# A change to a kernel

A Trainium2 kernel in raw Bass. Each change is traced through the code before it is run; then its result is given, and at the end why.

## The inputs

From the reference program:

~~~python
D_MODEL = 2048
BATCH = 1
SEQ = 256
DEPTH = 1
DEC_BATCH = 8
DEC_SEQ = 1
PAST_LEN = 2048
PAGE_SIZE = 128
HEAD_DIM = 64
D_INNER = 2 * D_MODEL
N_HEADS = D_INNER // HEAD_DIM
N_GROUPS = 8
D_STATE = 128
CONV_K = 4
CONV_DIM = D_INNER + 2 * N_GROUPS * D_STATE
CHUNK = 128
D_POOL = D_MODEL
POOL_WINDOWS = (2, 4, 8, 16)
POOL_GROUPS = len(POOL_WINDOWS)
POOL_GC = D_POOL // POOL_GROUPS
POOL_BUF = max(POOL_WINDOWS) - 1
D_FF = 5504
FFN_K = 3
D_IN_TOTAL = D_INNER + CONV_DIM + N_HEADS + D_POOL + 2 * D_MODEL
IN_SPLITS = (D_INNER, D_INNER + CONV_DIM, D_INNER + CONV_DIM + N_HEADS,
             D_INNER + CONV_DIM + N_HEADS + D_POOL)
ALPHA = (2 * DEPTH) ** 0.25
BETA = (8 * DEPTH) ** -0.25
LN_EPS = 1e-5
RMS_EPS = 1e-5
kernel_name = "ssd_pool_gated_hybrid_deepnorm_step"
~~~

The reference program's inputs, by name, type and shape:

~~~text
x_prompt: float32 [1, 256, 2048]
x_sample: float32 [8, 1, 2048]
state_ssm: float32 [1, 8, 64, 64, 128]
state_ssd_conv: float32 [1, 8, 3, 6144]
state_pool: float32 [1, 8, 15, 2048]
state_ffn_conv: float32 [1, 8, 2, 11008]
w_in: float32 [1, 2048, 16448]
b_gate: float32 [1, 4096]
conv_w: float32 [1, 4, 6144]
conv_b: float32 [1, 6144]
dt_bias: float32 [1, 64]
a_log: float32 [1, 64]
d_skip: float32 [1, 64]
ssd_norm_w: float32 [1, 4096]
w_ssd_branch: float32 [1, 4096, 2048]
w_pool: float32 [1, 4, 512, 512]
pool_scale: float32 [1, 2048]
w_out: float32 [1, 2048, 2048]
ln1_g: float32 [1, 2048]
ln1_b: float32 [1, 2048]
w_up: float32 [1, 2048, 11008]
ffn_conv_w: float32 [1, 3, 11008]
ffn_conv_b: float32 [1, 11008]
w_down: float32 [1, 5504, 2048]
ln2_g: float32 [1, 2048]
ln2_b: float32 [1, 2048]
~~~

## The kernel

This version passes the check below. Parts that the changes do not touch are left out, as marked.

~~~python
from contextlib import ExitStack
import numpy as np
import concourse.bass as bass
from concourse import mybir
F32 = mybir.dt.float32
F32R = mybir.dt.float32r
ACT = mybir.ActivationFunctionType
ALU = mybir.AluOpType
AX_X = mybir.AxisListType.X
P = 128
D_MODEL = 2048
SEQ = 256
NS = 8
T = SEQ + NS
D_INNER = 2 * D_MODEL
HEAD_DIM = 64
N_HEADS = D_INNER // HEAD_DIM
G = 8
D_STATE = 128
CONV_K = 4
CHUNK = 128
WINDOWS = (2, 4, 8, 16)
POOL_BUF = max(WINDOWS) - 1
D_FF = 5504
FFN_K = 3
ALPHA = 2.0 ** 0.25
EPS = 1e-5
KT = D_MODEL // P
GT = D_INNER // G // P
HG = N_HEADS // G
JF = D_FF // P
CT = 2 + GT
UW = CONV_K - 1 + SEQ + NS * CONV_K
CVW = UW - (CONV_K - 1)
PW = 16 + T
FW = FFN_K - 1 + SEQ + NS * FFN_K
FCW = FW - (FFN_K - 1)
HT = 8
RING = 4
EW = 2 * NS + 2 + CHUNK
C_CONV = 0
C_NORM = C_CONV + G * CT * 5
C_GATE = C_NORM + G * GT
C_PSC = C_GATE + 2 * KT
C_LN = C_PSC + KT
C_FC = C_LN + 4 * KT
C_HEAD = C_FC + JF * 2 * 4
N_PAR = C_HEAD + 3
K_ID, K_TRI, K_LOW, K_ONE, K_E = 0, P, 2 * P, 3 * P, 4 * P
K_MASK = K_E + GT * P
K_RC = K_MASK + G
N_CON = K_RC + 16
def wait(e, sem, value):
    if not (isinstance(value, int) and value <= 0):
        e.wait_ge(sem, value)
def bass_hybrid_layer(nc, A, O):
    ctx = ExitStack()
    with ctx:
        def sem(name):
            return ctx.enter_context(nc.semaphore(name))
        place = [(nc.sbuf_base + 63) // 64 * 64]
        def sb(name, shape, dt=F32):
            offset = place[0]
            place[0] += (int(np.prod(shape)) * 4 + 31) // 32 * 32
            assert place[0] <= nc.sbuf_usable_end, (name, place[0], nc.sbuf_usable_end)
            return nc.alloc_sbuf_tensor_at(name, [P, *shape], dt, offset=offset).ap()
# ... lines 67 to 119 left out
        place[0] = staging
        pa = sb("pool_a", [4, 16 + SEQ])
        pb = sb("pool_b", [4, 16 + SEQ])
        pp = sb("pooled", [4, T])
        assert place[0] <= scb_at
# ... lines 125 to 152 left out
        acc = [ctx.enter_context(nc.psum_tensor(f"acc{i}", [P, 512], F32)) for i in range(4)]
        seg_b, tp_b, yd_b, misc = (ctx.enter_context(nc.psum_tensor(n, [P, 512], F32))
                                   for n in ("seg", "turned", "y_heads", "misc"))
        raw_landed = [sem(f"raw_landed{i}") for i in range(RING)]
        hi_ready, lo_ready, half_used = sem("hi_ready"), sem("lo_ready"), sem("half_used")
        acc_act, acc_dve = sem("acc_act"), sem("acc_dve")
        con_in, par_in, scb_in, x_in = sem("con_in"), sem("par_in"), sem("scb_in"), [sem(f"x_in{i}") for i in range(4)]
        spb_in, sfb_in = sem("spb_in"), sem("sfb_in")
# ... lines 161 to 172 left out
        pool_step, snew, ty_ready, red_done = sem("pool_step"), sem("snew"), sem("ty_ready"), sem("red_done")
        dve_step = sem("dve_step")
        vsq_ready, ssq_mm, ms_ready, std_ready = sem("vsq_ready"), sem("ssq_mm"), sem("ms_ready"), sem("std_ready")
        rstd_ready, y3_ready, yhi_ready, ylo_ready = sem("rstd_ready"), sem("y3_ready"), sem("yhi_ready"), sem("ylo_ready")
# ... lines 177 to 190 left out
        FIRST_HALF = 2
        PLAIN = [("s", i) for i in range(CT)] + [("z", i) for i in range(GT)] + [("p", 0), ("p", 1)]
        WITH_W = PLAIN[:CT] + [("w", i) for i in range(GT)] + PLAIN[CT:]
        ALL = WITH_W
        DT_DONE, DT_TOK, DT_ACT = 20, 21, 6
        ACT_POOL, ACT_GATE, ACT_UP = 12 * G + 4, 12 * G + KT, 12 * G + KT + 2 * KT
        DVE_OUT, DVE_DOWN = GT * GT * G, GT * GT * G + KT
        Q_EARLY, Q_TAIL, Q_POOL, Q_GATE, Q_OUT, Q_UP, Q_DOWN = 62, 64, 66, 66, 82, 90, 133
        DOWN_TILES = [8, 7, 7, 7, 7, 7]
        N_HALVES = 4 * (Q_DOWN + 24) + 2
        def q_of(g, lag):
            return 8 * g - 2 if lag else 0
        def slots(lag):
            off, out = FIRST_HALF, []
            for kind, i in ALL:
                if kind == "w" and not lag:
                    out.append((kind, i, None))
                else:
                    out.append((kind, i, off))
                    off += 2
            return out
        def prompt_and_rows(u, s):
            return u[:, s, CONV_K - 1 + SEQ:UW].rearrange("p (b f) -> p b f", f=CONV_K)
# ... lines 214 to 219 left out
        def ln_column(n, bias, m):
            at = C_LN + 2 * KT * n + KT * bias + m
            return par[:, at:at + 1]
        def window_sums(e, i, a, b, signal, count):
            src, width = poolu[:, 4 * i:4 * i + 4, 0:16 + SEQ], 1
            while width < WINDOWS[i]:
                dst, lo = (b if src is a else a), 2 * width - 1
                e.tensor_tensor(dst[:, :, lo:16 + SEQ], src[:, :, lo:16 + SEQ],
                                src[:, :, lo - width:16 + SEQ - width], ALU.add).then_inc(signal, 1)
                e.wait_ge(signal, count())
                src, width = dst, 2 * width
            return src
        block = ctx.enter_context(nc.Block())
        @block.sync
        def _(sp):
            def load(src, q, off, tiles=HT):
                wait(sp, lo_ready, 4 * q + off - RING + 1)
                sp.dma_start(raw[:, off % RING, 0:tiles * P], src).then_inc(raw_landed[off % RING], 16)
            def slab(src, q, off):
                load(src[:, 0:HT * P], q, off)
                load(src[:, HT * P:2 * HT * P], q, off + 1)
            def iteration(g, lag):
                q = q_of(g, lag)
                for kind, i, off in slots(lag):
                    if kind == "w":
                        if lag:
                            slab(A["w_branch"][g - 1, i], q, off)
                    else:
                        slab(A["w_in"][g, {"s": 0, "z": CT, "p": CT + GT}[kind] + i], q, off)
# ... lines 249 to 261 left out
            for i in range(4):
                slab(A["w_pool"][i], Q_POOL, 2 + 2 * i)
            with sp.Fori(1, KT // 2) as i:
                for j in range(4):
# ... lines 266 to 284 left out
        def _(pool):
            def load_state(g, i):
                slot, turn = i % 2, 2 * g + i // 2
                wait(pool, st_out[slot], 16 * turn)
                wait(pool, ty_ready, 4 * g + i - 1)
                pool.dma_start(st[:, slot].rearrange("p b t n -> p (b t n)"),
                               A["state"][g, i]).then_inc(st_in[slot], 16)
            def iteration(g, lag):
                wait(pool, conv_done, 24 * g)
# ... lines 294 to 301 left out
                for u in range(4):
                    wait(pool, bc_mm, 4 * g)
                    wait(pool, seg_mm, 4 * g + u)
                    pool.tensor_tensor(diag, tri.unsqueeze(1).to_broadcast([P, 4, P]),
                                       tok[:, 2 + u // 2, bass.ds(HG * g + 4 * (u % 2), 4)].unsqueeze(2)
                                       .to_broadcast([P, 4, P]), ALU.mult).then_inc(t_ready, 1)
                pool.wait_ge(acc_act, 12 * g + CT)
                pool.wait_ge(ubuf_ready, g + 1)
                pool.tensor_copy(cpo[:, g], u6[:, :, SEQ:SEQ + 3])
# ... lines 311 to 360 left out
            added = iter(range(1, 5))
            assert window_sums(pool, 3, qa, qb, widest_sum, lambda: next(added)) is qb
            pool.wait_ge(pool_rows, 2)
            pool.dma_start(O["pool_s"], spb).then_inc(pool_out, 16)
            pool.dma_start(O["pool_p"], ppo).then_inc(pool_out, 16)
            def sum_rows(base):
                with pool.Fori(0, KT) as m:
                    pool.wait_ge(res_ready, base + m + 1)
                    pool.wait_ge(rsum_done, base + base // KT + m + 1)
                    pool.tensor_tensor(rsum, rsum, res[:, m], ALU.add).then_inc(rsum_done, 1)
            sum_rows(0)
# ... lines 372 to 377 left out
            def low_of_odd(m):
                pool.wait_ge(x1hi_ready, m + 1)
                pool.tensor_tensor(x1lo[:, m], res[:, m], x1hi[:, m].bitcast(F32), ALU.subtract).then_inc(x1lo_odd, 1)
            def odd_tiles(n):
                pool.wait_ge(lnr_ready, n + 1)
                for m in range(1, KT, 2):
                    pool.tensor_tensor(res[:, m], res[:, m], lnr[:, 3], ALU.mult).then_inc(odd_normed, 1)
                    if n == 0 and m >= 5:
                        low_of_odd(m - 4)
                if n == 0:
                    for m in (KT - 3, KT - 1):
                        low_of_odd(m)
# ... lines 390 to 392 left out
            with pool.Fori(0, JF) as j:
# ... lines 394 to 396 left out
                pool.tensor_copy(uf_rows[:, :, :, 0:2], sfb[:, j]).then_inc(fbuf_ready, 1)
                pool.wait_ge(acc_act, ACT_UP + 2 * j + 2)
                pool.wait_ge(fbuf_ready, j + 1)
                pool.tensor_copy(fpo[:, j], uf[:, :, SEQ:SEQ + 2])
# ... lines 401 to 409 left out
        def _(pe):
            def half(q, off, tiles, hi, lo, bank_wait=None, tile_wait=None):
                slot = off % RING
                pe.wait_ge(lo_ready, 4 * q + off + 1)
                for n, (bank, k, first, last) in enumerate(tiles):
# ... lines 415 to 422 left out
                    ins = pe.matmul(out, w_lo, hi[:, k], start=False, stop=last)
                ins.then_inc(half_used, 1)
            def slab(q, off, bank, hi, lo, bank_wait, tile_wait=None):
                half(q, off, [(bank, k, k == 0, False) for k in range(HT)], hi, lo, bank_wait, tile_wait)
                half(q, off + 1, [(bank, HT + k, False, k == HT - 1) for k in range(HT)], hi, lo, None, tile_wait)
            def slab_of_4(q, off, banks, hi, lo, bank_wait):
                for h in range(2):
                    half(q, off + h, [(banks[2 * h + n // 4], n % 4, n % 4 == 0, n % 4 == 3) for n in range(HT)],
                         hi, lo, lambda n, h=h: bank_wait(2 * h + n // 4))
            def branch(q, off, i, before, first_wait):
                def bank_wait(r):
                    if i == 0:
                        first_wait(r)
                    else:
                        pe.wait_ge(acc_dve, before + 4 * (i - 1) + r + 1)
                return bank_wait
            for c in range(4):
# ... lines 440 to 447 left out
                if c % 2 == 1:
                    ins.then_inc(half_used, 1)
            def dt_products():
                pe.wait_ge(con_in, 16)
                pe.wait_ge(dt_dve, DT_DONE)
                for n, row in enumerate((0, 0, 1, 1)):
                    ins = pe.transpose(seg_b[:, 64 * n:64 * n + 64], dts[0:64, row, P * (n % 2):P * (n % 2 + 1)],
                                       ident[0:64, 0:64])
                ins.then_inc(dt_mm, 1)
                pe.wait_ge(dt_dve, DT_TOK)
                da = tok[:, 2:4, :].rearrange("p c h -> p (c h)")
                pe.matmul(tp_b[:, 0:P], tri, da, start=True, stop=True)
                pe.matmul(tp_b[:, P:2 * P], ones, da, start=True, stop=True)
                pe.matmul(yd_b[0:64, 0:P], tok[:, 3, :], tri, start=True, stop=True).then_inc(dt_mm, 1)
            def per_channel(g):
                pe.wait_ge(exr_ready, g + 1)
                wait(pe, yo_read, g)
                wait(pe, ms_ready, g)
                for t in range(GT):
                    bank = (tp_b, misc)[t // 2]
                    ins = pe.matmul(bank[:, EW * (t % 2):EW * (t % 2 + 1)], con[:, K_E + P * t:K_E + P * (t + 1)],
                                    exg, start=True, stop=True)
                ins.then_inc(exp_mm, 1)
            def square_sum(turn):
                pe.wait_ge(vsq_ready, turn)
                pe.wait_ge(st1_ready, turn)
                pe.matmul(misc[:, 0:T], ones, rs[:, 1], start=True, stop=True).then_inc(ssq_mm, 1)
            def decay(g, u):
                pe.wait_ge(t_ready, 4 * g + u + 1)
                wait(pe, dec_ready, 4 * g + u)
                if u == 0:
                    wait(pe, yd_read, 8 * g)
                pe.matmul(seg_b[:, :], low, diag_f, start=True, stop=True).then_inc(seg_mm, 1)
            def rows(g, i):
                pe.wait_ge(dg_ready, 4 * g + i + 1)
                wait(pe, bc_ready, 4 * g + i)
                if i == 0:
                    wait(pe, yd_read, 8 * g)
                pe.matmul(yd_b[:, :], ones, diag_f, start=True, stop=True).then_inc(bc_mm, 1)
            def cb(g):
                pe.wait_ge(xbc_ready, 2 * g + 1)
                pe.wait_ge(exps_ready, 2 * g + 2)
                wait(pe, ms_ready, g)
                for c in range(2):
                    part = slice(c * P, (c + 1) * P)
                    pe.matmul(misc[:, part], xbc[:, 0, part], xbc[:, 1, part], start=True, stop=True)
                for c in range(2):
                    ins = pe.transpose(misc[:, (2 + c) * P:(3 + c) * P], xbc[:, 0, c * P:(c + 1) * P], ident)
                ins.then_inc(cb_mm, 1)
            def x_turned(g, c):
                pe.wait_ge(xbc_ready, 2 * g + 2)
                pe.wait_ge(exps_ready, 2 * g + 2)
                if c:
                    pe.wait_ge(xdt_ready, 4 * g + 2)
                for t in range(GT):
                    ins = pe.transpose(tp_b[:, t * P:(t + 1) * P], xbc[:, 2 + t, c * P:(c + 1) * P], ident)
                ins.then_inc(xt_mm, 1)
            def state(g, c):
                pe.wait_ge(xdt_ready, 4 * g + 2 * c + 2)
                pe.wait_ge(btok_ready, g + 1)
                pe.wait_ge(cbm_ready, g + 1)
                if c:
                    pe.wait_ge(s0_ready, g + 1)
                pe.matmul(misc[:, :], btok[:, c], xde[:, c], start=True, stop=True).then_inc(st_mm, 1)
            def y_heads(g, c):
                pe.wait_ge(m_ready, 4 * g + 2 * c + 2)
                pe.wait_ge(xdt_ready, 4 * g + 2 * c + 2)
                pe.wait_ge(bc_ready, 4 * g + 4)
                if c:
                    pe.wait_ge(yd_read, 8 * g + 4)
                for t in range(GT):
                    bank = (yd_b, seg_b)[t // 2]
                    ins = pe.matmul(bank[:, 256 * (t % 2):256 * (t % 2 + 1)], xdt[:, c, t * P:(t + 1) * P],
                                    dec[:, 2 * c + t // 2, 2 * (t % 2):2 * (t % 2) + 2].rearrange("p h i -> p (h i)"),
                                    start=True, stop=True)
                ins.then_inc(yd_mm, 1)
            def y_state(g):
                pe.wait_ge(s0_ready, g + 1)
                pe.wait_ge(xdt_ready, 4 * g + 4)
                for t in range(GT):
                    ins = pe.matmul(tp_b[:, t * P:(t + 1) * P], s0[:, t * P:(t + 1) * P], xbc[:, 1, P:2 * P],
                                    start=True, stop=True)
                ins.then_inc(yo_mm, 1)
            def iteration(g, lag):
                q = q_of(g, lag)
                seen = 0
                for kind, i, off in slots(lag):
                    if kind == "w":
                        if lag:
                            if i == 0:
                                pe.wait_ge(ylo_ready, g)
                            slab_of_4(q, off, [(2 + r) % 4 for r in range(4)], yhi, ylo,
                                      branch(q, off, i, GT * GT * (g - 1),
                                             lambda r: pe.wait_ge(acc_act, 12 * g + 3 + r)))
                    else:
                        if kind == "z" and lag:
                            free = (acc_dve, GT * GT * (g - 1) + 13 + i)
                        else:
                            free = (acc_act, 12 * g - 3 + seen)
                        slab(q, off, seen % 4, xhi, xlo, lambda n: wait(pe, *free))
                        seen += 1
# ... lines 549 to 561 left out
                    elif kind == "z":
                        if i == 0:
                            state(g, 0)
                        elif i == 1:
                            y_heads(g, 0)
                        elif i == 2:
                            state(g, 1)
                            y_heads(g, 1)
                        else:
# ... lines 571 to 576 left out
            for j in range(4):
                slab(Q_EARLY, 2 + 2 * j, j, xhi, xlo, lambda n, j=j: pe.wait_ge(acc_act, 12 * G + j - 3))
                if j == 1:
                    square_sum(G)
            pe.wait_ge(ylo_ready, G)
            for i in range(GT):
                slab_of_4(Q_TAIL, 2 + 2 * i, range(4), yhi, ylo,
                          branch(None, None, i, GT * GT * (G - 1), lambda r: pe.wait_ge(acc_act, 12 * G + 1 + r)))
            for i in range(4):
                pe.wait_ge(plo_ready, i + 1)
                slab_of_4(Q_POOL, 2 + 2 * i, range(4), phi[:, i % 2], plo[i % 2],
                          (lambda r: pe.wait_ge(acc_dve, DVE_OUT - 3 + r)) if i == 0 else
                          (lambda r, i=i: pe.wait_ge(acc_act, ACT_POOL + 4 * i - 3 + r)))
            with pe.Fori(1, KT // 2) as i:
                for j in range(4):
                    slab(Q_GATE + 2 * i, 2 + 2 * j, j, xhi, xlo,
                         lambda n, j=j: pe.wait_ge(acc_act, ACT_GATE + 4 * i + j - 3))
            def out_bank(i, j):
                pe.wait_ge(acc_act, ACT_UP + j - 3)
                pe.wait_ge(acc_dve, DVE_OUT + 4 * i + j - 3)
            with pe.Fori(0, KT // 4) as i:
# ... lines 598 to 601 left out
            def layer_norm(n):
                pe.wait_ge(rsum_done, (n + 1) * (KT + 1))
                pe.matmul(seg_b[:, 0:T], ones, rsum, start=True, stop=True).then_inc(mean_mm, 1)
                for c in range(4):
                    pe.wait_ge(sq_ready, 4 * n + c + 1)
                    for t in range(4):
                        ins = pe.matmul(tp_b[:, 0:T], ones, lsq[:, c % 2, t], start=c + t == 0, stop=c + t == 6)
                    ins.then_inc(sq_mm, 1)
            layer_norm(0)
            def up(j, tile_wait=None):
                for w in range(2):
                    slab(Q_UP + j, 2 + 2 * w, w, x1hi, x1lo, lambda n: pe.wait_ge(acc_act, ACT_UP + 2 * j + w - 1),
                         None if w else tile_wait)
            up(0, lambda k: pe.wait_ge((x1lo_even, x1lo_odd)[k % 2], k // 2 + 1))
            with pe.Fori(1, JF) as j:
                up(j)
            pe.wait_ge(acc_act, ACT_UP + 2 * JF)
            with pe.Fori(0, KT // 4) as i:
                for j in range(4):
# ... lines 621 to 630 left out
        def _(act):
            def split(q, off, tiles=HT):
                slot = off % RING
                act.wait_ge(raw_landed[slot], 16 * (q + off // RING + 1))
                wait(act, half_used, 4 * q + off - RING + 1)
                part = slice(0, tiles * P)
                act.activation(whi[:, slot, part], raw[:, slot, part], ACT.Copy).then_inc(hi_ready, 1)
            def slab_done(q, off):
                split(q, off + RING)
                act.wait_ge(half_used, 4 * q + off + 2)
            split(0, 0)
            split(0, 1)
# ... lines 643 to 653 left out
            act.activation(exr[0:64, NS:2 * NS], dts[0:64, 1, SEQ:T], ACT.Exp).then_inc(dt_act, 1)
            act.wait_ge(dt_mm, 2)
            act.activation(exr[0:64, 2 * NS + 2:EW], yd_b[0:64, 0:P], ACT.Exp).then_inc(dt_act, 1)
            act.wait_ge(dt_dve, DT_TOK + 2)
            act.activation(ctot.rearrange("p c h -> p (c h)"), tp_b[:, P:2 * P], ACT.Exp).then_inc(dt_act, 1)
            act.activation(fe.rearrange("p c h -> p (c h)"), fe.rearrange("p c h -> p (c h)"), ACT.Exp).then_inc(dt_act, 1)
            def iteration(g, lag):
                q = q_of(g, lag)
                seen = 0
                for kind, i, off in slots(lag):
                    if off is not None:
                        slab_done(q, off)
                    if kind == "s":
                        bank = acc[seen % 4]
                        if i == 0:
                            wait(act, conv_done, 24 * g)
                            wait(act, ust_done, g)
                        act.activation(u6[:, i, CONV_K - 1:CONV_K - 1 + SEQ], bank[:, 0:SEQ], ACT.Copy)
                        act.activation(u_rows[:, i, :, CONV_K - 1], bank[:, SEQ:T], ACT.Copy).then_inc(acc_act, 1)
                        seen += 1
                        split(q, off + RING + 1)
                        if i == 4:
                            act.wait_ge(exp_mm, g + 1)
                            wait(act, ty_ready, 4 * g)
                            wait(act, vsq_ready, g)
                            for h, part in enumerate((tp_b, misc)):
                                act.activation(exps[:, 2 * h:2 * h + 2], part[:, 0:2 * EW].rearrange(
                                    "p (t e) -> p t e", t=2), ACT.Copy).then_inc(exps_ready, 1)
                        if i == 3 and lag:
                            act.wait_ge(ms_ready, g)
                            act.activation(rs[:, 1], rs[:, 0], ACT.Sqrt).then_inc(std_ready, 1)
                        if i >= 2:
                            u = i - 2
                            act.wait_ge(seg_mm, 4 * g + u + 1)
                            act.activation(dec[:, u].rearrange("p h i -> p (h i)"), seg_b[:, :],
                                           ACT.Exp).then_inc(dec_ready, 1)
                        if i == 4 and lag:
                            act.wait_ge(y3_ready, 4 * g)
                            act.activation(yhi, y3, ACT.Copy).then_inc(yhi_ready, 1)
                        if i == 5:
                            for part, steps in ((slice(0, 2), 8), (slice(2, CT), 24)):
                                act.wait_ge(conv_done, 24 * g + steps)
                                act.activation(xbc[:, part], xbc[:, part], ACT.Silu).then_inc(xbc_ready, 1)
                    elif kind == "w":
                        if lag:
                            split(q, off + RING + 1)
                        act.wait_ge(bc_mm, 4 * g + i + 1)
                        wait(act, ty_ready, 4 * g)
                        act.activation(bc_f[:, i], yd_b[:, :], ACT.Copy).then_inc(bc_ready, 1)
                        if i == 1:
                            act.wait_ge(cb_mm, g + 1)
                            act.wait_ge(cbm_ready, g + 1)
                            act.activation(btok.rearrange("p c n -> p (c n)"), misc[:, 2 * P:4 * P],
                                           ACT.Copy).then_inc(btok_ready, 1)
                    elif kind == "z":
                        wait(act, vsq_ready, g)
                        act.activation(zs[:, i], acc[seen % 4][:, 0:T], ACT.Silu).then_inc(acc_act, 1)
                        seen += 1
                        split(q, off + RING + 1)
                        if i == 0:
                            act.wait_ge(st_mm, 2 * g + 1)
                            wait(act, st1_ready, g)
                            act.activation(s0, misc[:, :], ACT.Copy).then_inc(s0_ready, 1)
                        elif i < 3:
                            c = i - 1
                            act.wait_ge(yd_mm, 2 * g + i)
                            wait(act, y3_ready, 4 * g)
                            for b, bank in enumerate((yd_b, seg_b)):
                                for h in range(2):
                                    rows = slice(64 * h, 64 * h + 64)
                                    act.activation(yt[rows, 2 * b:2 * b + 2, c * P:(c + 1) * P],
                                                   bank[rows, :].rearrange("p (t h i) -> p t h i", t=2, h=2)[:, :, h],
                                                   ACT.Copy).then_inc(yd_read, 1)
                    else:
                        act.activation(poolu[:, 2 * g + i, 16:PW], acc[seen % 4][:, 0:T], ACT.Copy).then_inc(acc_act, 1)
                        seen += 1
                        split(q, off + RING + 1)
            iteration(0, False)
            with act.Fori(1, G) as g:
                iteration(g, True)
            def gate(q, i, j):
                slab_done(q, 2 + 2 * j)
                if i is not None:
                    act.wait_ge(mx_step, 4 * i + 2 * (j // 2) + 1)
                act.activation(sg[:, j], acc[j][:, 0:T], ACT.Sigmoid,
                               bias=par[:, bass.ds(C_GATE + (0 if i is None else 4 * i) + j, 1)]).then_inc(acc_act, 1)
                split(q, 2 + 2 * j + RING + 1)
            def high_of_mix(m, a):
                act.wait_ge(mx_ready, m + 1)
                act.activation(mhi[:, m], mx[:, a, 0], ACT.Copy).then_inc(mhi_ready, 1)
            for j in range(4):
                if j == 2:
                    act.wait_ge(ms_ready, G)
                    act.activation(rs[:, 1], rs[:, 0], ACT.Sqrt).then_inc(std_ready, 1)
                elif j == 3:
                    act.wait_ge(y3_ready, 4 * G)
                    act.activation(yhi, y3, ACT.Copy).then_inc(yhi_ready, 1)
                gate(Q_EARLY, None, j)
            def round_pooled(i):
                act.wait_ge(pooled, i + 1)
                wait(act, half_used, 4 * Q_POOL + 2 + 2 * (i - 1))
                act.activation(phi[:, i % 2], pp, ACT.Copy).then_inc(phi_ready, 1)
            for i in range(GT):
                for h in range(2):
                    split(Q_TAIL, 2 + 2 * i + h + RING)
                if i in (1, 2):
                    round_pooled(i - 1)
            for i in range(4):
                for h in range(2):
                    split(Q_POOL, 2 + 2 * i + h + RING)
                    act.wait_ge(half_used, 4 * Q_POOL + 3 + 2 * i + h)
                    for r in range(2 * h, 2 * h + 2):
                        m = 4 * i + r
                        act.activation(yb[:, m], acc[r][:, 0:T], ACT.Copy,
                                       scale=par[:, C_PSC + m:C_PSC + m + 1]).then_inc(acc_act, 1)
                if i < 2:
                    round_pooled(i + 2)
            act.wait_ge(conv_out, 32)
            for m in range(2):
                high_of_mix(m, m)
            with act.Fori(1, KT // 2) as i:
                for j in range(4):
                    gate(Q_GATE + 2 * i, i, j)
                    if j % 2:
                        high_of_mix(2 * i + j // 2, j // 2)
            with act.Fori(0, KT // 4) as i:
                for n in range(8):
                    split(Q_OUT + 2 * i, 2 + n + RING)
            def layer_norm(n):
                for c in range(4):
                    act.wait_ge(rc_ready, 4 * n + c + 1)
                    wait(act, sq_mm, 4 * n + c - 1)
                    act.activation(lsq[:, c % 2], res[:, 4 * c:4 * c + 4], ACT.Square).then_inc(sq_ready, 1)
                act.wait_ge(var_ready, n + 1)
                act.activation(lnr[:, 2], lnr[:, 1], ACT.Sqrt).then_inc(lnstd, 1)
            def weigh_odd(n, m):
                act.wait_ge(odd_normed, (KT * n + m + 1) // 2)
                act.activation(res[:, m], res[:, m], ACT.Identity, bias=ln_column(n, 1, m),
                               scale=ln_column(n, 0, m)).then_inc(y_odd, 1)
            layer_norm(0)
            act.wait_ge(pool_out, 32)
            for m in range(KT):
                if m % 2:
                    weigh_odd(0, m)
                    act.wait_ge(y_odd, m // 2 + 1)
                    act.activation(x1hi[:, m], res[:, m], ACT.Copy).then_inc(x1hi_ready, 1)
                else:
                    act.wait_ge(even_normed, m // 2 + 1)
                    act.activation(x1hi[:, m], res[:, m], ACT.Identity, bias=ln_column(0, 1, m)).then_inc(x1hi_ready, 1)
            def gated_high(j):
                act.wait_ge(fh_ready, 2 * j + 2)
                act.activation(hhi[:, j], hh, ACT.Copy).then_inc(fhi_ready, 1)
            def up(j, first):
                for w in range(2):
                    q, off = Q_UP + j, 2 + 2 * w
                    split(q, off + RING)
                    if w:
                        act.wait_ge(fconv, 6 * j + 4)
                        act.activation(fc[:, 0], fc[:, 0], ACT.Silu).then_inc(fsilu, 1)
                    act.wait_ge(half_used, 4 * q + off + 2)
                    wait(act, fconv, 6 * j - 2 + 3 * w)
                    act.wait_ge(fst_done, j + 1)
                    act.activation(uf[:, w, FFN_K - 1:FFN_K - 1 + SEQ], acc[w][:, 0:SEQ], ACT.Copy)
                    act.activation(uf[:, w, FFN_K - 1 + SEQ:FW].rearrange("p (b f) -> p b f", f=FFN_K)[:, :, FFN_K - 1],
                                   acc[w][:, SEQ:T], ACT.Copy).then_inc(acc_act, 1)
                    split(q, off + RING + 1)
                    if not first and not w:
                        gated_high(j - 1)
            up(0, True)
            with act.Fori(1, JF) as j:
                up(j, False)
            gated_high(JF - 1)
            def down(i, last):
                for j in range(4):
                    for n in range(6):
                        if not (last and j == 3 and n >= 2):
                            split(Q_DOWN + 6 * i, 2 + 6 * j + n + RING, DOWN_TILES[(n + RING) % 6])
            with act.Fori(0, KT // 4 - 1) as i:
                down(i, False)
            down(KT // 4 - 1, True)
            layer_norm(1)
            for m in range(1, KT, 2):
                weigh_odd(1, m)
        @block.vector
        def _(dve):
            def split(q, off, tiles=HT):
                slot = off % RING
                dve.wait_ge(hi_ready, 4 * q + off + 1)
                part = slice(0, tiles * P)
                dve.tensor_tensor(wlo[:, slot, part], raw[:, slot, part], whi[:, slot, part].bitcast(F32),
                                  ALU.subtract).then_inc(lo_ready, 1)
            def head(row):
                return dts[0:64, row]
            chain = [0]
            def then(ins):
                ins.then_inc(dt_dve, 1)
                chain[0] += 1
                dve.wait_ge(dt_dve, chain[0])
            dve.memset(poolu[:, :, 0:16], 0.0)
            dve.memset(u6[:, :, 0:CONV_K - 1], 0.0).then_inc(zeroed, 1)
            split(0, 0)
            split(0, 1)
            for c in range(4):
                part = slice(4 * c, 4 * c + 4)
                dve.wait_ge(xhi_ready, c + 1)
                dve.tensor_tensor(xlo[:, part], ya[:, part], xhi[:, part].bitcast(F32),
                                  ALU.subtract).then_inc(xlo_ready, 1)
# ... lines 861 to 864 left out
            then(dve.memset(exr, 0.0))
            dve.wait_ge(half_used, 2)
            dve.wait_ge(par_in, 16)
            then(dve.tensor_scalar(head(2), misc[0:64, 0:T], par[0:64, C_HEAD:C_HEAD + 1], None, ALU.add))
# ... lines 869 to 898 left out
            then(dve.tensor_copy(exr[0:64, 2 * NS:2 * NS + 2],
                                 par[0:64, C_HEAD + 2:C_HEAD + 3].to_broadcast([64, 2])))
            state = {"n": 0, "base": 0}
            def step():
                state["n"] += 1
                return state["base"] + state["n"]
            def convolve(g, tiles, done):
                for k in range(CONV_K):
                    for s in tiles:
                        u, x = u6[:, s, k:k + CVW], xbc[:, s]
                        tap = conv_w[:, g, s, k:k + 1]
                        if k == 0:
                            ins = dve.tensor_scalar(x, u, tap, conv_w[:, g, s, CONV_K:CONV_K + 1], ALU.mult, ALU.add)
                        else:
                            dve.wait_ge(conv_done, 24 * g + done - 1)
                            ins = dve.scalar_tensor_tensor(out=x, in0=u, scalar=tap, in1=x, op0=ALU.mult, op1=ALU.add)
                        ins.then_inc(conv_done, 1)
                        done += 1
            def normalise(g, turn):
                dve.wait_ge(ssq_mm, turn)
                dve.tensor_scalar(rs[:, 0], misc[:, 0:T], 1.0 / (GT * P), EPS, ALU.mult, ALU.add).then_inc(ms_ready, 1)
                dve.wait_ge(std_ready, turn)
                dve.reciprocal(rs[:, 0], rs[:, 1]).then_inc(rstd_ready, 1)
                dve.wait_ge(rstd_ready, turn)
                for t in range(GT):
                    dve.scalar_tensor_tensor(out=y3[:, t], in0=yt[:, t], scalar=norm_w[:, g, t:t + 1], in1=rs[:, 0],
                                             op0=ALU.mult, op1=ALU.mult).then_inc(y3_ready, 1)
            def low_of_y(turn):
                dve.wait_ge(yhi_ready, turn)
                dve.tensor_tensor(ylo, y3, yhi.bitcast(F32), ALU.subtract).then_inc(ylo_ready, 1)
            def branch(q, off, i, first_bank):
                for h in range(2):
                    split(q, off + h + RING)
                    dve.wait_ge(half_used, 4 * q + off + h + 1)
                    for r in range(2 * h, 2 * h + 2):
                        m = 4 * i + r
                        dve.tensor_tensor(ya[:, m], ya[:, m], acc[(first_bank + r) % 4][:, 0:T],
                                          ALU.add).then_inc(acc_dve, 1)
            def sample_sum(g, i):
                dve.wait_ge(ty_ready, 4 * g + i + 1)
                dve.tensor_reduce(yt[:, :, SEQ + 2 * i:SEQ + 2 * i + 2].rearrange("p t b -> p b t"), ty, AX_X,
                                  ALU.add).then_inc(red_done, 1)
            def gate_y(turn):
                sample_sum(turn - 1, 3)
                dve.wait_ge(red_done, 4 * turn)
                dve.tensor_tensor(yt[:, :, SEQ:T], yt[:, :, SEQ:T], sml[:, 0], ALU.add).then_inc(dve_step, 1)
                now = step()
                dve.wait_ge(acc_act, 12 * turn)
                dve.wait_ge(dve_step, now)
                dve.tensor_tensor(yt, yt, zs, ALU.mult).then_inc(dve_step, 1)
                now = step()
                dve.wait_ge(dve_step, now)
                dve.tensor_tensor(y3, yt, yt, ALU.mult).then_inc(dve_step, 1)
                now = step()
                dve.wait_ge(dve_step, now)
                dve.tensor_reduce(rs[:, 1], y3.rearrange("p t i -> p i t"), AX_X, ALU.add).then_inc(vsq_ready, 1)
            def mask_decays(g, c, half):
                u = 2 * c + half
                dve.wait_ge(cbm_ready, g + 1)
                dve.wait_ge(dec_ready, 4 * g + u + 1)
                dve.tensor_tensor(dec[:, u], dec[:, u], cbm[:, c].unsqueeze(1).to_broadcast([P, 4, P]),
                                  ALU.mult).then_inc(m_ready, 1)
            def heads(row, g):
                return row[:, bass.ds(HG * g, HG)].unsqueeze(2).to_broadcast([P, HG, HEAD_DIM])
            def by_head(x):
                return x.rearrange("p (h d) -> p h d", h=HG)
            def iteration(g, lag):
# ... lines 966 to 971 left out
                for kind, i, off in slots(lag):
# ... lines 973 to 979 left out
                    if kind == "s":
                        if lag:
                            if i == 0:
                                gate_y(g)
                            elif i == 3:
                                normalise(g - 1, g)
                        if i % 2:
                            if i == 1:
                                dve.wait_ge(ubuf_ready, g + 1)
                                wait(dve, yo_mm, g)
                                wait(dve, pool_step, 9 * g)
                                wait(dve, ty_ready, 4 * g)
                            dve.wait_ge(acc_act, 12 * g + i + 1)
                            convolve(g, (i - 1, i), 4 * (i - 1))
                    elif kind == "w":
                        if i == 1:
                            dve.wait_ge(cb_mm, g + 1)
                            dve.tensor_tensor(cbm, misc[:, 0:2 * P].rearrange("p (c i) -> p c i", c=2),
                                              tri.unsqueeze(1).to_broadcast([P, 2, P]), ALU.mult).then_inc(cbm_ready, 1)
                            dve.wait_ge(cbm_ready, g + 1)
                        elif i >= 2:
                            c = i - 2
                            dve.wait_ge(xt_mm, 2 * g + c + 1)
                            dve.tensor_tensor(by_head(xdt[:, c]), by_head(tp_b[:, :]), heads(tok[:, c], g),
                                              ALU.mult).then_inc(xdt_ready, 1)
                            dve.tensor_tensor(by_head(xde[:, c]), by_head(tp_b[:, :]), heads(fe[:, c], g),
                                              ALU.mult).then_inc(xdt_ready, 1)
                            mask_decays(g, 0, c)
                    elif kind == "z":
                        if i < 2:
                            mask_decays(g, 1, i)
                            sample_sum(g, i)
                        if i == 2:
                            wait(dve, s1_out, 16 * g)
                            dve.wait_ge(s0_ready, g + 1)
                            dve.tensor_tensor(by_head(s1), by_head(s0), heads(ctot[:, 1], g),
                                              ALU.mult).then_inc(dve_step, 1)
                            now = step()
                            dve.wait_ge(st_mm, 2 * g + 2)
                            dve.wait_ge(dve_step, now)
                            dve.tensor_tensor(s1, s1, misc[:, :], ALU.add).then_inc(st1_ready, 1)
                        if i == 3:
                            dve.wait_ge(yo_mm, g + 1)
                            part = y3[:, :, 0:P]
                            dve.tensor_tensor(part, tp_b[:, :].rearrange("p (t i) -> p t i", t=GT),
                                              exps[:, :, 2 * NS + 2:EW], ALU.mult).then_inc(yo_read, 1)
                            dve.wait_ge(yo_read, g + 1)
                            dve.wait_ge(yd_read, 8 * g + 8)
                            dve.tensor_tensor(yt[:, :, P:SEQ], yt[:, :, P:SEQ], part, ALU.add).then_inc(dve_step, 1)
                            now = step()
                            dve.wait_ge(dve_step, now)
                            for t in range(GT):
                                dve.scalar_tensor_tensor(out=yt[:, t, 0:SEQ], in0=xbc[:, 2 + t, 0:SEQ],
                                                         scalar=exps[:, t, 2 * NS:2 * NS + 1], in1=yt[:, t, 0:SEQ],
                                                         op0=ALU.mult, op1=ALU.add).then_inc(dve_step, 1)
                                step()
                            sample_sum(g, 2)
                            dve.tensor_tensor(sml[:, 0], xbc_s[:, 2:CT], exps[:, :, 2 * NS:2 * NS + 1].to_broadcast(
                                [P, GT, NS]), ALU.mult).then_inc(dve_step, 1)
                            step()
            iteration(0, False)
            first, state["n"] = state["n"], 0
            per_group = first + 3
            with dve.Fori(1, G) as g:
                state["base"] = per_group * g - 3
                iteration(g, True)
            assert state["n"] == per_group
            state["base"], state["n"] = per_group * G - 3, 0
            rc = con[:, K_RC:K_RC + 16]
            def prompt_means(i, src):
                win, part = WINDOWS[i], poolu[:, 4 * i:4 * i + 4]
                wait(dve, phi_ready, i)
                wait(dve, plo_ready, i)
                dve.scalar_tensor_tensor(out=pp[:, :, 0:SEQ], in0=src[:, :, 16:16 + SEQ], scalar=1.0 / win,
                                         in1=part[:, :, 16:16 + SEQ], op0=ALU.mult, op1=ALU.subtract
                                         ).then_inc(dve_step, 1)
                few = win - 1
                small = psm[:, :, 0:few]
                dve.tensor_tensor(small, src[:, :, 16:16 + few], rc[:, 0:few].unsqueeze(1).to_broadcast([P, 4, few]),
                                  ALU.mult).then_inc(dve_step, 1)
                step()
                dve.wait_ge(dve_step, step())
                dve.tensor_tensor(pp[:, :, 0:few], small, part[:, :, 16:16 + few], ALU.subtract).then_inc(dve_step, 1)
                dve.wait_ge(dve_step, step())
            def sample_means(i):
                win, part = WINDOWS[i], poolu[:, 4 * i:4 * i + 4]
                if i == 0:
                    dve.wait_ge(spb_in, 16)
                    dve.tensor_copy(spb[:, :, :, POOL_BUF], poolu[:, :, 16 + SEQ:PW]).then_inc(pool_rows, 1)
                    dve.tensor_copy(ppo, poolu[:, :, 16 + SEQ - POOL_BUF:16 + SEQ]).then_inc(pool_rows, 1)
                    dve.wait_ge(pool_rows, 1)
                dve.tensor_reduce(psm[:, :, 16:16 + NS], spb[:, 4 * i:4 * i + 4, :, 16 - win:16], AX_X,
                                  ALU.add).then_inc(dve_step, 1)
                dve.wait_ge(dve_step, step())
                dve.scalar_tensor_tensor(out=pp[:, :, SEQ:T], in0=psm[:, :, 16:16 + NS], scalar=1.0 / win,
                                         in1=part[:, :, 16 + SEQ:PW], op0=ALU.mult, op1=ALU.subtract
                                         ).then_inc(pooled, 1)
            def low_of_pooled(i):
                dve.wait_ge(phi_ready, i + 1)
                dve.tensor_tensor(plo[i % 2], pp, phi[:, i % 2].bitcast(F32), ALU.subtract).then_inc(plo_ready, 1)
            early = [lambda h, j=j: split(Q_EARLY, 2 + 2 * j + h + RING) for j in range(4)]
            early[0](0)
            dve.wait_ge(acc_act, 12 * G)
            dve.wait_ge(conv_done, 24 * G)
            dve.wait_ge(ust_done, G)
            dve.wait_ge(pool_step, 9 * G - 8)
            dve.wait_ge(dve_step, state["base"])
            prompt_means(0, window_sums(dve, 0, pa, pb, dve_step, step))
            early[0](1)
            early[1](0)
            gate_y(G)
            early[1](1)
            sums_1 = window_sums(dve, 1, pa, pb, dve_step, step)
            normalise(G - 1, G)
            early[2](0)
            early[2](1)
            early[3](0)
            low_of_y(G)
            early[3](1)
            for i in range(GT):
                branch(Q_TAIL, 2 + 2 * i, i, 0)
                if i == 0:
                    sample_means(0)
                elif i == 1:
                    low_of_pooled(0)
                    prompt_means(1, sums_1)
                    sample_means(1)
                elif i == 2:
                    low_of_pooled(1)
                    sums_2 = window_sums(dve, 2, pa, pb, dve_step, step)
                else:
                    prompt_means(2, sums_2)
                    sample_means(2)
            for i in range(4):
                for h in range(2):
                    split(Q_POOL, 2 + 2 * i + h + RING)
                if i == 0:
                    low_of_pooled(2)
                    dve.wait_ge(widest_sum, 4)
                    prompt_means(3, qb)
                    sample_means(3)
                elif i == 1:
                    low_of_pooled(3)
            def mix(i, a):
                m, j = 2 * i + a, 2 * a
                dve.wait_ge(acc_act, ACT_GATE + 4 * i + j + 2)
                dve.tensor_tensor(mx[:, a, 0], sg[:, j], ya[:, m], ALU.mult).then_inc(mx_step, 1)
                dve.tensor_tensor(mx[:, a, 1], sg[:, j + 1], yb[:, m], ALU.mult).then_inc(mx_step, 1)
                dve.wait_ge(mx_step, 4 * i + 2 * a + 3)
                dve.tensor_tensor(mx[:, a, 0], mx[:, a, 0], mx[:, a, 1], ALU.add).then_inc(mx_ready, 1)
                dve.wait_ge(mhi_ready, m + 1)
                dve.tensor_tensor(mlo[:, m], mx[:, a, 0], mhi[:, m].bitcast(F32), ALU.subtract).then_inc(mlo_ready, 1)
            dve.memset(mx, 0.0).then_inc(mx_step, 1)
            dve.wait_ge(mx_step, 1)
            for a in range(2):
                mix(0, a)
            with dve.Fori(1, KT // 2) as i:
                for j in range(4):
                    for h in range(2):
                        split(Q_GATE + 2 * i, 2 + 2 * j + h + RING)
                    if j % 2:
                        mix(i, j // 2)
            def residual(bank, m, hi, lo, count):
                dve.scalar_tensor_tensor(out=res[:, m], in0=hi[:, m].bitcast(F32), scalar=ALPHA, in1=acc[bank][:, 0:T],
                                         op0=ALU.mult, op1=ALU.add).then_inc(acc_dve, 1)
                dve.wait_ge(acc_dve, count)
                dve.scalar_tensor_tensor(out=res[:, m], in0=lo[:, m].bitcast(F32), scalar=ALPHA, in1=res[:, m],
                                         op0=ALU.mult, op1=ALU.add).then_inc(res_ready, 1)
            with dve.Fori(0, KT // 4) as i:
                for j in range(4):
                    split(Q_OUT + 2 * i, 2 + 2 * j + RING)
                    dve.wait_ge(half_used, 4 * (Q_OUT + 2 * i) + 4 + 2 * j)
                    residual(j, 4 * i + j, xhi, xlo, DVE_OUT + 4 * i + j + 1)
                    split(Q_OUT + 2 * i, 2 + 2 * j + RING + 1)
            def low_of_even(m):
                dve.wait_ge(x1hi_ready, m + 1)
                dve.scalar_tensor_tensor(out=x1lo[:, m], in0=res[:, m], scalar=ln_column(0, 1, m),
                                         in1=x1hi[:, m].bitcast(F32), op0=ALU.add, op1=ALU.subtract
                                         ).then_inc(x1lo_even, 1)
            def layer_norm(n):
                def wide(row):
                    return lnr[:, row].unsqueeze(1).to_broadcast([P, 4, T])
                dve.wait_ge(mean_mm, n + 1)
                dve.wait_ge(res_ready, KT * (n + 1))
                dve.tensor_scalar(lnr[:, 0], seg_b[:, 0:T], 1.0 / D_MODEL, None, ALU.mult).then_inc(mu_ready, 1)
                dve.wait_ge(mu_ready, n + 1)
                for c in range(4):
                    part = res[:, 4 * c:4 * c + 4]
                    dve.tensor_tensor(part, part, wide(0), ALU.subtract).then_inc(rc_ready, 1)
                dve.wait_ge(sq_mm, 4 * n + 4)
                dve.tensor_scalar(lnr[:, 1], tp_b[:, 0:T], 1.0 / D_MODEL, EPS, ALU.mult, ALU.add).then_inc(var_ready, 1)
                dve.wait_ge(lnstd, n + 1)
                dve.reciprocal(lnr[:, 3], lnr[:, 2]).then_inc(lnr_ready, 1)
                dve.wait_ge(lnr_ready, n + 1)
                dve.wait_ge(rc_ready, 4 * n + 4)
                for m in range(0, KT, 2):
                    dve.scalar_tensor_tensor(out=res[:, m], in0=res[:, m], scalar=ln_column(n, 0, m), in1=lnr[:, 3],
                                             op0=ALU.mult, op1=ALU.mult).then_inc(even_normed, 1)
                    if n == 0 and m >= 4:
                        low_of_even(m - 4)
                    elif n == 1:
                        dve.wait_ge(even_normed, (KT + m) // 2 + 1)
                        dve.tensor_scalar(res[:, m], res[:, m], ln_column(1, 1, m), None, ALU.add).then_inc(y_even, 1)
                if n == 0:
                    for m in (KT - 4, KT - 2):
                        low_of_even(m)
            layer_norm(0)
            dve.memset(uf[:, :, 0:FFN_K - 1], 0.0).then_inc(fconv, 1)
            dve.wait_ge(fconv, 1)
            fc_s = fc[:, :, SEQ:FCW].rearrange("p w (b f) -> p w b f", f=FFN_K)
            def gated_product(j):
                dve.wait_ge(fsilu, j + 1)
                dve.wait_ge(fconv, 6 * j + 7)
                wait(dve, flo_ready, j)
                dve.tensor_tensor(hh[:, 0:SEQ], fc[:, 0, 0:SEQ], fc[:, 1, 0:SEQ], ALU.mult).then_inc(fh_ready, 1)
                dve.tensor_tensor(hh[:, SEQ:T], fc_s[:, 0, :, FFN_K - 1], fc_s[:, 1, :, FFN_K - 1],
                                  ALU.mult).then_inc(fh_ready, 1)
            def gated_low(j):
                dve.wait_ge(fhi_ready, j + 1)
                dve.tensor_tensor(hlo[:, j], hh, hhi[:, j].bitcast(F32), ALU.subtract).then_inc(flo_ready, 1)
            def up(j, first):
                for w in range(2):
# ... lines 1202 to 1204 left out
                    split(Q_UP + j, 2 + 2 * w + RING + 1)
                    dve.wait_ge(acc_act, ACT_UP + 2 * j + w + 1)
                    dve.wait_ge(fbuf_ready, j + 1)
                    wait(dve, fh_ready, 2 * j)
# ... lines 1209 to 1223 left out
            def down(i, last):
                for j in range(4):
                    for n in range(6):
                        if not (last and j == 3 and n >= 2):
                            split(Q_DOWN + 6 * i, 2 + 6 * j + n + RING, DOWN_TILES[(n + RING) % 6])
                    dve.wait_ge(half_used, 4 * (Q_DOWN + 6 * i) + 2 + 6 * j + 6)
                    residual(j, 4 * i + j, x1hi, x1lo, DVE_DOWN + 4 * i + j + 1)
            with dve.Fori(0, KT // 4 - 1) as i:
# ... lines 1232 to 1234 left out
def kernel(x_prompt, x_sample, state_ssm, state_ssd_conv, state_pool, state_ffn_conv, w_in, b_gate, conv_w, conv_b,
# ... lines 1236 to 1240 left out
    def arr(a):
        return np.asarray(a)
    def blocks(w, cols, k_tiles):
        w = w.reshape(k_tiles, P, -1)
        return np.stack([w[:, :, c:c + P].transpose(1, 0, 2).reshape(P, -1) for c in cols])
    def columns(v):
        return v.reshape(-1, P).T
# ... lines 1248 to 1279 left out
    arrays = {
# ... lines 1281 to 1290 left out
        "params": params,
        "state": st.transpose(2, 0, 4, 1, 3, 5).reshape(G, 4, P, -1),
        "conv_rows": arr(state_ssd_conv)[0].reshape(NS, 3, -1, P)[:, :, conv_tiles].transpose(4, 2, 3, 0, 1),
        "pool_rows": np.concatenate([arr(state_pool)[0], np.zeros((NS, 1, D_MODEL), f32)], axis=1)
# ... lines 1295 to 1304 left out
    A = {k: nc.dram_tensor(f"in_{k}", v.shape, F32, kind="ExternalInput").ap() for k, v in arrays.items()}
    O = {k: nc.dram_tensor(f"out_{k}", s, F32, kind="ExternalOutput").ap() for k, s in outs.items()}
# ... lines 1307 to 1310 left out
    def conv_rows(a):
        a = np.moveaxis(a, 0, -1)
        rows = a.shape[2:-1]
        parts = [a[:, 2:].reshape(G * GT, *rows, P), a[:, 0], a[:, 1]]
        a = np.concatenate(parts)
        return np.moveaxis(a, 0, -2).reshape(*rows, -1)
# ... lines 1317 to 1329 left out
~~~

## The check

Each version is built for the chip and then run in the instruction-level simulator with its race detector on. The run must end, and the outputs must be finite and agree with the reference within bounds. A version can fail by a data race, a semaphore race, a deadlock, NaN or inf, wrong values, a read of memory that it has not written, or a refusal by the build. The simulator fills memory that was never written with NaN and refuses most reads of bytes that still belong to an earlier tile. The race detector takes semaphore waits and drains, with what follows from them, as order. Queue order serves between TensorE's matmuls and transposes, except in the row-tile case below; on another engine it does not order a compute instruction's write after an earlier compute instruction's read, whatever the distance. It also counts as data races, when nothing orders them, two engines on one PSUM bank and 32-partition quadrant, reads included; two matmuls from different row tiles of one tiling mode into one bank and quadrant; and two Pool instructions in which different Q7 cores both read or both write the same 16 partitions, the cores being counted from each operand's start partition. A wait on an engine's compute instruction covers its earlier compute instructions. Most reads of SBUF or PSUM bytes last written under another tensor's name are refused, padding included.

## Change 1, to the kernel above

~~~diff
--- before.py
+++ after.py
@@ -754,10 +754,10 @@
                 wait(act, half_used, 4 * Q_POOL + 2 + 2 * (i - 1))
                 act.activation(phi[:, i % 2], pp, ACT.Copy).then_inc(phi_ready, 1)
             for i in range(GT):
+                if i in (1, 2):
+                    round_pooled(i - 1)
                 for h in range(2):
                     split(Q_TAIL, 2 + 2 * i + h + RING)
-                if i in (1, 2):
-                    round_pooled(i - 1)
             for i in range(4):
                 for h in range(2):
                     split(Q_POOL, 2 + 2 * i + h + RING)
@@ -1079,19 +1079,17 @@
                 dve.tensor_tensor(plo[i % 2], pp, phi[:, i % 2].bitcast(F32), ALU.subtract).then_inc(plo_ready, 1)
             early = [lambda h, j=j: split(Q_EARLY, 2 + 2 * j + h + RING) for j in range(4)]
             early[0](0)
-            dve.wait_ge(acc_act, 12 * G)
+            early[0](1)
+            gate_y(G)
+            early[1](0)
             dve.wait_ge(conv_done, 24 * G)
             dve.wait_ge(ust_done, G)
             dve.wait_ge(pool_step, 9 * G - 8)
-            dve.wait_ge(dve_step, state["base"])
             prompt_means(0, window_sums(dve, 0, pa, pb, dve_step, step))
-            early[0](1)
-            early[1](0)
-            gate_y(G)
             early[1](1)
-            sums_1 = window_sums(dve, 1, pa, pb, dve_step, step)
             normalise(G - 1, G)
             early[2](0)
+            sums_1 = window_sums(dve, 1, pa, pb, dve_step, step)
             early[2](1)
             early[3](0)
             low_of_y(G)
~~~

### Trace

1. Diff, in order.
 - ACT tail loop: `round_pooled(i - 1)` for i = 1, 2 moves ahead of `split(Q_TAIL, 2 + 2*i + h + RING)`. It touches phi, pp, pooled, half_used, phi_ready, and through the splits whi and hi_ready.
 - DVE, after `early[0](0)`: the waits on acc_act 12*G and on the dve_step base are removed. `early[0](1)`, `gate_y(G)` and `early[1](0)` move ahead of `prompt_means(0, ...)`. They touch wlo, yt, y3, rs, pa, pb, dve_step.
 - DVE: `sums_1` moves after `normalise(G - 1, G)` and `early[2](0)`. It touches pa and pb.

2. Numbering of halves. PE `half` at (q, off) waits for lo_ready 4*q+off+1, and its increment makes half_used that same number: the four-tile start gives 2 (c = 1, 3), then off 2 gives 3. With Q_TAIL = 64, branch i owns off 2+2i and 3+2i: i=0 is 259, 260; i=1 is 261, 262; i=2 is 263, 264; i=3 is 265, 266.

3. Hunk 1, what does the moved call require? `act.wait_ge(pooled, i + 1)`, then `wait(act, half_used, 4 * Q_POOL + 2 + 2 * (i - 1))`. For round_pooled(0) that is 264+2-2 = 264. So PE must finish both halves of tail branch i=2 first.

4. ACT state at that point. The last early gate, j=3, splits Q_EARLY off 13: index 248+13 = 261, hi_ready 262. Tail i=0 splits off 6 and 7, making hi_ready 263 and 264. In the new i=1 trip, round_pooled(0) comes next. The splits of off 8 and 9 (hi_ready 265, 266) stand behind it on ACT.

5. Is pooled >= 1 reachable? DVE branch i=0 splits off 6 and 7, needing hi_ready 263 and 264, which exist, then adds banks after half_used 259 and 260. `sample_means(0)` then increments pooled. That wait closes.

6. Can half_used reach 264? PE branch i=1 (off 4, 5) has its lo halves and takes the banks freed by DVE branch i=0, giving half_used 262. PE branch i=2 uses bank_wait `pe.wait_ge(acc_dve, before + 4 * (i - 1) + r + 1)`, that is before+5 for r=0. DVE's additions in branch i=1 supply it.
 DVE branch i=1 begins with `split(q, off + h + RING)` at off 4+4 = 8, whose first line waits for hi_ready 256+8+1 = 265. Its additions follow that split. ACT's split of off 8 supplies 265.
 The cycle is ACT (half_used 264) -> PE (acc_dve before+5) -> DVE (hi_ready 265) -> ACT. Values freeze at half_used 262 and hi_ready 264.

7. Did the old order avoid it? It split off 8 and 9 first, needing only half_used 261 and 262. DVE could then free all four banks and PE could reach 264. The trip i=2 similarly needs 266 with off 10 and 11 behind it. Part of `half` is left out (the place where bank_wait is called), but slab_of_4 passes it for the banks that each half writes, and those banks hold branch i=1's unread sums.

8. Hunk 2: does DVE stall earlier? `early[0](1)` is off 7, split by ACT after the gate-0 sigmoid; `early[1](0)` is off 8, split in gate 1's slab_done. Gate 2 waits for ms_ready G, which DVE's normalise gives before `early[2](0)` needs off 10. PE's `square_sum(G)` follows slab 1, whose lo halves were made in the last iteration. No cycle forms.
 The removed acc_act wait is inside gate_y (`dve.wait_ge(acc_act, 12 * turn)`), ahead of the window sums. The removed base wait is covered by gate_y's red_done 4*turn wait on its own latest reduction, a wait covering earlier DVE work, and later by dve_step base+1.

9. dve_step counts: gate_y takes base+1 to base+3 with its own waits, and window_sums and prompt_means then count on through the same `step`. Increments and Python calls move together.

10. Hunk 3: window 2 leaves its sum in pa; prompt_means(0) reads it and waits for its last step. sums_1 then writes pa and pb, with the result in pb. Normalise and the split use neither as printed. It closes.

11. Weighing: the DVE reorder holds. The ACT move closes a three-engine cycle on every schedule, in the first tail trip that calls round_pooled. Neither pooled nor any other printed increment opens it. The forecast is a deadlock, before any pooled high part is written.

Verdict before the run: it deadlocks (chance of passing: 3 in 100).

### Result

The version deadlocked.

~~~text
DeadlockException: Deadlock detected!
simulate(): machine quiescent with 48 timeline(s) still parked — deadlock:
  core 0 I-1241: parked on SemWait { wait: SyncWait { sync_type: semaphore, id: 179, ant_name: Some("res_ready"), wait_mode: sem_ge_reg, wait_value: None, wait_reg: Some("Pool_tmp_1238") }, receive_overhead_ns: 8 }
  core 0 I-3495: parked on SemWait { wait: SyncWait { sync_type: semaphore, id: 108, ant_name: Some("acc_dve"), wait_mode: sem_ge_imm, wait_value: Some(117), wait_reg: None }, receive_overhead_ns: 29 }
~~~

## Trying a fix

Step 6 found this. PE is parked on acc_dve 117, which is 112 + 4*(2-1) + 0 + 1, the first bank_wait of tail branch 2; Pool's res_ready is downstream. ACT must split halves 8 and 9 before `round_pooled(0)`, and halves 10 and 11 before `round_pooled(1)`.

~~~diff
--- before.py
+++ after.py
@@ -755,8 +755,8 @@
                 act.activation(phi[:, i % 2], pp, ACT.Copy).then_inc(phi_ready, 1)
             for i in range(GT):
+                for h in range(2):
+                    split(Q_TAIL, 2 + 2 * i + h + RING)
                 if i in (1, 2):
                     round_pooled(i - 1)
-                for h in range(2):
-                    split(Q_TAIL, 2 + 2 * i + h + RING)
             for i in range(4):
                 for h in range(2):
~~~

With hi_ready 265 and 266 supplied first, DVE frees the four banks up to acc_dve 120, PE reaches half_used 264, and ACT can round. The second rounding closes likewise at 266. The reordered DVE calls stay. The risk is an ordering fault in them that the deadlock hid, such as an alias of `pa` or `pb` in left-out lines; gate_y's waits and the kept guards before prompt_means make this unlikely. Chance of passing: 90 in 100.

The patched version passed the check.

The run confirms that, with offsets 8 and 9 split before the first rounding and offsets 10 and 11 before the second, the tail drains and the DVE reorder passes in this arrangement. The patched version was not run on a chip. The patch cures the fault but gives up the whole ACT move. The `half_used` wait in `round_pooled` is another place to mend for i = 0 and 1, if the left-out placement of `phi` allows it.

## Why change 1 failed

The deciding rule comes from the code: an engine runs its waits in program order, so a wait must not stand ahead of work that the awaited count depends on. Before the change, both ACT splits of each trip stood ahead of the rounding and kept the ring open.

A chip would hang too (not run); the Trainium skill's page on debugging hangs names unsatisfiable semaphore waits as a cause.

The trace in hindsight. The forecast was right, and step 6 decided it. Recounted, the frozen values 262 and 264 hold, as do 261 and 262 in step 7 and the second blockage at 266.

Step 7 rested on the partly left-out `half` for where `bank_wait` is called, and the parked wait in the message supports it. The patched version keeps the DVE reorder and passes, which supports steps 8 to 10 for the simulator, with the ACT calls in their old order.

To carry over. When a call with a semaphore wait moves ahead of work that feeds other engines, compute the value it waits for and trace whether reaching it needs an increment now queued behind the call. Check also whether a buffer-reuse wait is needed for the first uses of each slot.
